# A change to a kernel

A Trainium2 kernel in raw Bass. Each change is traced through the code before it is run; then its result is given, and at the end why.

## The inputs

From the reference program:

~~~python
D_MODEL = 1024
BATCH = 1
SEQ = 256
DEPTH = 2
CONV_CH = D_MODEL // 2
CONV_WIDTH = 31
SB_HEADS = 8
SB_HEAD_DIM = 64
SB_WIDTH = SB_HEADS * SB_HEAD_DIM
Q_BLOCK = 128
EV_IN = 2 * CONV_CH + 3 * SB_WIDTH
EV_OUT_IN = CONV_CH + SB_WIDTH
LRU_WIDTH = D_MODEL
LRU_BLOCKS = 8
LRU_BLOCK_SIZE = LRU_WIDTH // LRU_BLOCKS
LRU_CONV_WIDTH = 4
LRU_C = 8.0
N_GROUPS = 4
EXPERTS_PER_GROUP = 4
N_EXPERTS = N_GROUPS * EXPERTS_PER_GROUP
TOP_K = 2
GROUP_SCORE_K = 2
D_FF_EXPERT = 512
MOE_BLOCK = 128
N_EVEN = (DEPTH + 1) // 2
N_ODD = DEPTH // 2
EPS = 1e-6
GRID_W = 64
CTX_LEN = 256
HEAD_DIM = 64
BLOCK = 128
WINDOW = 128
A_HEADS = 4
A_KV_HEADS = 2
B_HEADS = 4
B_KV_HEADS = 2
C_HEADS = 8
C_Q_RANK = 256
C_KV_RANK = 128
C_NOPE_DIM = 64
C_ROPE_DIM = 32
C_V_DIM = 64
D_MIX = (A_HEADS + B_HEADS) * HEAD_DIM + C_HEADS * C_V_DIM
D_FF = 4 * D_MODEL
ROPE_THETA = 10000.0
NORM_EPS = 1e-6
NEG_INF = -1e30
DEEPNORM_ALPHA = (2 * DEPTH) ** 0.25
DEEPNORM_BETA = (8 * DEPTH) ** -0.25
def setup_inputs(seed=0):
    out = dict(first_inputs(seed))
    for name, value in second_inputs(seed + 1).items():
        if name != "x":
            out[name + "_2"] = value
    return out
def setup_inputs(seed=0):
    import zlib
    import numpy as np
    out = dict(_drawn_inputs(seed))
    spreads = {}
    factors = {'ev_dw_b': 3.266,
     'ev_ln_g': 3.429,
     'ev_ln_b': 5.492,
     'ev_q_g': 2.865,
     'ev_k_g': 4.342,
     'od_conv_b': 2.675,
     'od_rg_b': 8.0,
     'od_ig_b': 4.665,
     'ctx_2': 6.501,
     'c_ctx_2': 2.748,
     'b_mod_2': 7.107,
     'sink_a_2': 64.0,
     'q_norm_b_2': 8.0,
     'k_norm_b_2': 8.0,
     'mla_q_norm_2': 8.0,
     'mla_kv_norm_2': 8.0,
     'w_uq_2': 5.377,
     'w_uk_2': 5.838}
    for name, (base, spread) in spreads.items():
        noise = np.random.default_rng([zlib.crc32(name.encode()), seed]).standard_normal(out[name].shape)
        drawn = base * np.exp(spread * noise) if base else spread * noise
        out[name] = __import__('jax').numpy.asarray(drawn.astype(out[name].dtype))
    for name, factor in factors.items():
        out[name] = (out[name] * factor).astype(out[name].dtype)
    return out
~~~

## The kernel

This version passes the check below. Parts that the changes do not touch are left out, as marked.

~~~python
import math
from contextlib import ExitStack
import numpy as np
import concourse.bass as bass
from concourse import mybir
P = 128
CW = 2048
NSLOT = 10
NCHUNK = 24 * 4 + 14 + 13 + 2 * 96 + 2 * 44
CAP = 64
EPS = 1e-6
ALPHA = 4.0 ** 0.25
PARAMS = [
    ("c", 8), ("c2", 8), ("cc2", 8), ("mod_b0", 48), ("mod_b1", 48), ("b_mod0", 48), ("b_mod1", 48),
    ("mixg0", 8), ("mixg1", 8), ("ffng0", 8), ("ffng1", 8), ("dww", 124), ("dwb", 4), ("lng", 4), ("lnb", 4),
    ("evq", 1), ("evk", 1), ("odw", 32), ("odb", 8), ("rgb", 8), ("igb", 8), ("lam", 8),
    ("qn0", 1), ("qn1", 1), ("kn0", 1), ("kn1", 1), ("mq0", 2), ("mq1", 2), ("mkv0", 1), ("mkv1", 1),
    ("l1g0", 8), ("l1g1", 8), ("l1b0", 8), ("l1b1", 8), ("l2g0", 8), ("l2g1", 8), ("l2b0", 8), ("l2b1", 8),
    ("rb", 16), ("sink0", 4), ("sink1", 4), ("rw", 128),
]
POFF = {}
_o = 0
# ... lines 23 to 25 left out
NPAR = _o
CONSTS = [("ident", 128), ("ones", 128), ("blk64", 128), ("ntri", 128), ("nones", 128), ("strict", 128),
          ("iota", 256), ("win0", 128), ("win1", 128), ("rot64", 128), ("rot32", 128), ("lt", 16),
          ("cos64", 256), ("sin64", 256), ("cos32", 256), ("sin32", 256)]
COFF = {}
# ... lines 31 to 34 left out
NCON = _o
def constants():
    c = np.zeros((P, NCON), np.float32)
    def put(name, a):
        o, w = COFF[name]
        c[:a.shape[0], o:o + a.shape[1]] = a
# ... lines 41 to 66 left out
    def angles(dim):
        n = dim // 4
        inv = np.power(np.float32(10000.0), -np.arange(n, dtype=np.float32) / np.float32(n)).astype(np.float32)
        t = np.arange(256)
        row, col = (t // 64).astype(np.float32), (t % 64).astype(np.float32)
        return np.concatenate([row[:, None] * inv, col[:, None] * inv], axis=1)
# ... lines 73 to 81 left out
    def __init__(self, sem, val):
        self.sem, self.val = sem, val
class Queue:
    def __init__(self, sem):
        self.sem, self.n, self.q, self.last, self.pending = sem, 0, [], None, []
    def __call__(self, fn, *after, sig=True):
        self.q.append((self.pending + list(after), fn, sig))
        self.pending = []
        if sig:
            self.n += 1
            self.last = Tok(self.sem, self.n)
            return self.last
    def emit(self, eng):
        self.regs = None
        self.run(eng, self.q, {})
    def run(self, eng, items, seen):
        def wait(after):
            for t in after:
                if t is None:
                    continue
                if isinstance(t, (list, tuple)):
                    wait(t)
                elif seen.get(t.sem.name, 0) < t.val:
                    eng.wait_ge(t.sem, t.val)
                    seen[t.sem.name] = t.val
# ... lines 107 to 109 left out
                if self.regs is None:
                    self.regs = [eng.alloc_register(f"n{i}_{self.sem.name}") for i in range(16)]
                for i in range(0, 16, 4):
                    eng.reg_load(self.regs[i:i + 4], item.ap[0:1, i:i + 4])
            elif isinstance(item, Above):
                with eng.If_lt(self.regs[item.reg], item.limit + 1):
                    eng.drain().then_inc(self.sem, item.n)
                with eng.Else():
                    self.run(eng, item.items, dict(seen))
            else:
                after, fn, sig = item
                wait(after)
                ins = fn(eng)
                if sig:
                    ins.then_inc(self.sem, 1)
class Load:
    def __init__(self, ap, after):
        self.ap, self.after = ap, after
class Above:
    def __init__(self, reg, limit, items, n):
        self.reg, self.limit, self.items, self.n = reg, limit, items, n
class Slot:
    def __init__(self, t):
        self.t, self.free = t, []
class Turn:
    def __init__(self, slots):
        self.slots, self.i = slots, -1
    def take(self):
        self.i = (self.i + 1) % len(self.slots)
        return self.slots[self.i]
def build(nc, d):
    F32 = mybir.dt.float32
    ALU = mybir.AluOpType
    ACT = mybir.ActivationFunctionType
    AX = mybir.AxisListType
    MUL, ADD, MAX, MIN, SUB = ALU.mult, ALU.add, ALU.max, ALU.min, ALU.subtract
    plan = []
    with ExitStack() as ctx:
        def sb(name, n):
            return ctx.enter_context(nc.sbuf_tensor(name, [P, n], F32))
        ring = sb("ring", NSLOT * CW)
        XXt = sb("XX", 8 * 512)
        HHt = sb("HH", 8 * 512)
        par = sb("par", NPAR)
        con = sb("con", NCON)
        modt = [sb(f"modt{i}", 96) for i in range(2)]
        cnt = ctx.enter_context(nc.sbuf_tensor("cnt", [P, 16], mybir.dt.int32))
        m1t = sb("m1t", 32)
        condt = sb("condt", 24)
        small = sb("small", 256)
        WORK = 20480
        work = sb("work", WORK)
        bank = [ctx.enter_context(nc.psum_tensor(f"bank{i}", [P, 512], F32)) for i in range(8)]
        slot_sem = [ctx.enter_context(nc.semaphore(f"s_slot{i}")) for i in range(NSLOT)]
        s_ctx = ctx.enter_context(nc.semaphore("s_ctx"))
        s_in = ctx.enter_context(nc.semaphore("s_in"))
        s_out = ctx.enter_context(nc.semaphore("s_out"))
        T = Queue(ctx.enter_context(nc.semaphore("s_pe")))
        V = Queue(ctx.enter_context(nc.semaphore("s_dve")))
        A = Queue(ctx.enter_context(nc.semaphore("s_act")))
        G = Queue(ctx.enter_context(nc.semaphore("s_pool")))
        XX = XXt[:, :].rearrange("p (k n) -> p k n", k=8)
        HH = HHt[:, :].rearrange("p (k n) -> p k n", k=8)
        def par_(name, i=0, n=1, rows=slice(0, P)):
            o, w = POFF[name]
            return par[rows, o + i:o + i + n]
        def con_(name, rows=slice(0, P), a=0, b=None):
            o, w = COFF[name]
            return con[rows, o + a:o + (w if b is None else b)]
        def tt(E, out, a, b, op, *after):
            return E(lambda e: e.tensor_tensor(out, a, b, op), *after)
        def ts(E, out, a, s1, s2, op0, op1, *after):
            if s2 is None:
                return E(lambda e: e.tensor_scalar(out, a, s1, None, op0), *after)
            return E(lambda e: e.tensor_scalar(out, a, s1, s2, op0, op1), *after)
        def stt(out, a, s, b, op0, op1, *after):
            return V(lambda e: e.scalar_tensor_tensor(out=out, in0=a, scalar=s, in1=b, op0=op0, op1=op1), *after)
        def cp(E, out, a, *after):
            return E(lambda e: e.tensor_copy(out, a), *after)
        def act(out, a, f, *after, scale=1.0, bias=0.0, accum=None):
            if accum is None:
                return A(lambda e: e.activation(out, a, f, bias=bias, scale=scale), *after)
            return A(lambda e: e.activation(out, a, f, bias=bias, scale=scale, accum_out=accum), *after)
        def mm(out, l, r, start, stop, *after, sig=False, skip=False):
            return T(lambda e: e.matmul(out, l, r, start=start, stop=stop, skip_group_check=skip), *after, sig=sig)
        def mms(out, pairs, *after):
            for i, (l, r) in enumerate(pairs):
                t = mm(out, l, r, i == 0, i == len(pairs) - 1, *(after if i == 0 else ()), sig=i == len(pairs) - 1)
            return t
        def tp(out, a, *after, sig=False):
            n = a.shape[0]
            return T(lambda e: e.transpose(out, a, con_("ident", slice(0, n), 0, n)), *after, sig=sig)
        def vrecip(out, a, *after):
            return V(lambda e: e.reciprocal(out, a), *after)
        def join():
            qs = (T, V, A, G)
            ends = [q.last for q in qs]
            for q in qs:
                q.pending = [t for t in ends if t is not None]
        def bc(ap, n):
            return ap.unsqueeze(1).broadcast_to([ap.shape[0], n, ap.shape[1]])
        class Chunk:
            def __init__(self, i):
                self.slot, self.released = i % NSLOT, None
                self.ready = Tok(slot_sem[self.slot], 16 * (i // NSLOT + 1))
                self.t = ring[:, self.slot * CW:(self.slot + 1) * CW]
            def view(self, k):
                return self.t.rearrange("p (k n) -> p k n", k=k)
        chunks = []
        def chunk(*key):
            plan.append(key)
            chunks.append(Chunk(len(chunks)))
            return chunks[-1]
        def above(reg, limit, body, slots):
            frees = [list(s.free) for s in slots]
            qs = (T, V, A)
            held = [(q.q, q.n) for q in qs]
            assert not any(q.pending for q in qs)
            for q in qs:
                q.q = []
            body()
            for q, (items, n) in zip(qs, held):
                if q.n > n:
                    items.append(Above(reg, limit, q.q, q.n - n))
                    q.last = Tok(q.sem, q.n)
                q.q = items
            for s, f in zip(slots, frees):
                s.free = f + list(s.free)
        banks = Turn([Slot(b) for b in bank])
        class Modulation:
            def __init__(self, which, l, conds, parts, bias, out, acc, banks):
                n = len(conds)
                self.acc, self.banks = [Slot(a) for a in acc], banks
                self.mod = modt[out][:, 0:48 * n].rearrange("p (j n) -> p j n", n=n)
                self.ends = []
                self.gen = self.parts(which, l, conds, parts, bias)
            def step(self, n=1):
                for _ in range(n):
                    next(self.gen, None)
            def end(self):
                for _ in self.gen:
                    pass
                return self.mod, self.ends
            def parts(self, which, l, conds, parts, bias):
                acc = self.acc
                for g in range(3):
                    on = [i for i in range(len(conds)) if g < parts[i]]
                    for k in range(8):
                        ck = chunk(which, l, k, g)
                        for i in on:
                            a, c = acc[i], conds[i][:, k:k + 1]
                            w = ck.view(8)
                            if k == 0:
                                t = ts(V, a.t, w, c, None, MUL, None, ck.ready, a.free, t_c)
                            else:
                                t = stt(a.t, w, c, a.t, MUL, ADD, ck.ready, a.end)
                            a.end = t
                        ck.released = t
                        yield
                    b = self.banks.take()
                    free = list(b.free)
                    for i in on:
                        for j in range(16):
                            t = mm(b.t[:, 16 * i + j:16 * i + j + 1], acc[i].t[:, j // 2, P * (j % 2):P * (j % 2) + P],
                                   con_("ones", b=1), True, True, acc[i].end, free, t_in, sig=j == 15)
                        acc[i].free = [t]
                        free = [tt(V, self.mod[:, 16 * g:16 * g + 16, i], b.t[:, 16 * i:16 * i + 16],
                                   par_(bias, 16 * g, 16), ADD, t)]
                        self.ends += free
                    b.free = free
                    yield
        loads = [(par[:, :], d["par"]), (con[:, :], d["con"]), (XX[:, :, 0:256], d["xT"])]
        t_in, t_ctx = Tok(s_in, 16 * len(loads)), Tok(s_ctx, 16)
        o = POFF["c"][0]
        t_c = act(condt[:, :], par[:, o:o + 24], ACT.Silu, t_in)
        cond1 = [condt[:, 0:8]]
        cond2 = [condt[:, 8:16], condt[:, 16:24]]
        sqw = work[:, 0:2048].rearrange("p (k n) -> p k n", k=8)
        rst = work[:, 2048:2304]
        std = work[:, 2304:2560]
        MW = 2560
        def rms_mod(x, gname, mod, s0, t_mod, t_x):
            ta = stt(m1t[:, 0:8], mod[:, s0 + 8:s0 + 16, 0], 1.0, par_(gname, 0, 8), ADD, MUL, t_mod)
            tq = tt(V, sqw, x, x, MUL, t_x)
            b = bank[0]
            t = mms(b[:, 0:256], [(con_("ones"), sqw[:, k, :]) for k in range(8)], tq)
            t = act(std, b[:, 0:256], ACT.Sqrt, t, scale=1.0 / 1024, bias=EPS)
            t = vrecip(rst, std, t)
            t = tt(V, sqw, x, bc(rst, 8), MUL, t)
            ends = []
            for k in range(8):
                ends.append(ts(V, HH[:, k, 0:256], sqw[:, k, :], m1t[:, k:k + 1], mod[:, s0 + k, 0:1], MUL, ADD, t, ta))
            return ends
        X1 = XX[:, :, 0:256]
        H1 = HH[:, :, 0:256]
        O1 = HH[:, :, 256:512]
        def moe(l, mod, t_h, which, ml, conds, parts, bias, out):
            w = [MW]
            def wk(n):
                w[0] += n
                return work[:, w[0] - n:w[0]]
            bR = bank[0]
            rw = par_("rw", 0, 128).rearrange("p (k e) -> p k e", k=8)
            for t2 in range(2):
                t = mms(bR[:, 16 * t2:16 * t2 + 16], [(H1[:, k, P * t2:P * t2 + P], rw[:, k, :]) for k in range(8)], t_h)
            sc, bi, top, sel, gate, mask, pq = [wk(32) for _ in range(7)]
            c1, c2 = wk(128), wk(128)
            gs, gsel, den, rden = wk(8), wk(8), wk(2), wk(2)
            g4 = lambda ap: ap.rearrange("p (g e) -> p g e", e=4)
            ge = lambda ap: ap.rearrange("p (g e f) -> p g e f", e=4, f=4)
            lt = con_("lt").rearrange("p (e f) -> p e f", e=4)
            def rank_below(out, v, n, lim, t):
                a = v.unsqueeze(2).broadcast_to([P, n, 4, 4])
                b = v.unsqueeze(3).broadcast_to([P, n, 4, 4])
                x1, x2 = ge(c1[:, 0:16 * n]), ge(c2[:, 0:16 * n])
                ta = tt(V, x1, a, b, ALU.is_gt, t)
                tb = tt(V, x2, a, b, ALU.is_equal, t)
                tb = tt(V, x2, x2, lt.unsqueeze(1).broadcast_to([P, n, 4, 4]), MUL, tb)
                tb = tt(V, x1, x1, x2, ADD, ta, tb)
                tb = V(lambda e: e.tensor_reduce(out, x1, AX.X, ADD), tb)
                return ts(V, out, out, float(lim), None, ALU.is_lt, None, tb)
            t_s = act(sc, bR[:, 0:32], ACT.Sigmoid, t)
            t_b = tt(V, bi.rearrange("p (a e) -> p a e", a=2), sc.rearrange("p (a e) -> p a e", a=2), bc(par_("rb", 0, 16), 2), ADD, t_s)
            t_t = rank_below(g4(top), g4(bi), 8, 2, t_b)
            t = tt(V, sel, bi, top, MUL, t_t)
            t = V(lambda e: e.tensor_reduce(gs, g4(sel), AX.X, ADD), t)
            t_g = rank_below(g4(gsel), g4(gs), 2, 1, t)
            t_m = tt(V, g4(mask), g4(top), gsel.unsqueeze(2).broadcast_to([P, 8, 4]), MUL, t_g)
            t = tt(V, sel, mask, sc, MUL, t_m)
            t = V(lambda e: e.tensor_reduce(den, sel.rearrange("p (a e) -> p a e", a=2), AX.X, ADD), t)
            t = vrecip(rden, den, t)
            t = tt(V, gate.rearrange("p (a e) -> p a e", a=2), sel.rearrange("p (a e) -> p a e", a=2),
                   rden.unsqueeze(2).broadcast_to([P, 2, 16]), MUL, t)
            t_gate = t
            bP = bank[1]
            mm(bP[:, 0:16], con_("strict"), mask[:, 0:16], True, True, t_m)
            mms(bP[:, 16:32], [(con_("strict"), mask[:, 16:32]), (con_("ones"), mask[:, 0:16])])
            t = mms(bP[:, 32:48], [(con_("ones"), mask[:, 0:16]), (con_("ones"), mask[:, 16:32])])
            t_pq = stt(pq, bP[:, 0:32], 1.0, mask, ADD, MUL, t)
            t_n = cp(V, cnt[0:1, :], bP[0:1, 32:48], t)
            for q in (T, V, A):
                q.q.append(Load(cnt, t_n))
            Pm = wk(2048).rearrange("p (a e c) -> p a e c", a=2, c=CAP)
            Pg = wk(2048).rearrange("p (a e c) -> p a e c", a=2, c=CAP)
            f3 = lambda ap: ap.rearrange("p a e c -> p (a e) c")
            t_P = tt(V, f3(Pm), bc(con_("iota", b=CAP), 32), pq.unsqueeze(2).broadcast_to([P, 32, CAP]), ALU.is_equal, t_pq)
            t_Pg = tt(V, f3(Pg), f3(Pm), gate.unsqueeze(2).broadcast_to([P, 32, CAP]), MUL, t_P, t_gate)
            rows = work[:, 0:2048].rearrange("p (a n) -> p a n", a=2)
            Y = [bank[4 + i // 2][:, 256 * (i % 2):256 * (i % 2) + 256] for i in range(8)]
            bs = Turn([Slot(bank[i]) for i in range(4)])
            for s in bs.slots:
                s.free = [t_s, t_pq, t_n]
            t_rows = []
            for a in range(2):
                for h in range(2):
                    b = bs.take()
                    for k in range(4):
                        t = tp(b.t[:, P * k:P * k + P], H1[:, 4 * h + k, P * a:P * a + P], b.free, t_h, sig=k == 3)
                    o_ = rows[:, a, 512 * h:512 * h + 512]
                    t_rows.append(act(o_, b.t[:, :], ACT.Copy, t) if h else cp(V, o_, b.t[:, :], t))
                    b.free = [t_rows[-1]]
            t_z = [V(lambda e, i=i: e.memset(bank[4 + i][:, :], 0.0)) for i in range(4)]
            xg = [Slot(wk(1024).rearrange("p (k c) -> p k c", k=8)) for _ in range(2)]
            ygT = [Slot(wk(1024).rearrange("p (k c) -> p k c", k=8)) for _ in range(2)]
            yg = [Slot(wk(1024)) for _ in range(2)]
            PT = [Slot(wk(256)) for _ in range(2)]
            ab = [Slot(wk(256).rearrange("p (m c) -> p m c", m=4)) for _ in range(2)]
            sl = Turn([Slot(wk(256)) for _ in range(2)])
            Px = Slot(wk(128).rearrange("p (a c) -> p a c", a=2))
            xx = Slot(wk(512).rearrange("p (k c) -> p k c", k=8))
            xs = Slot(wk(256))
            xa = [[Slot(wk(256).rearrange("p (m c) -> p m c", m=4)) for _ in range(3)] for _ in range(2)]
            xT_ = Slot(wk(512).rearrange("p (k c) -> p k c", k=8))
            xy = Slot(wk(1024))
            xP = Slot(wk(256))
            wts, tok = {}, {}
            def gather(p):
                x = xg[p % 2]
                tok["xg", p] = []
                for h in range(2):
                    b = bs.take()
                    for k in range(4):
                        o_ = 4 * h + k
                        t = mms(b.t[:, P * k:P * k + P],
                                [(rows[:, a, P * o_:P * o_ + P], Pm[:, a, 2 * p:2 * p + 2, :].rearrange("p e c -> p (e c)")) for a in range(2)],
                                b.free, t_rows, t_P)
                    o_ = x.t[:, 4 * h:4 * h + 4, :]
                    pv = b.t[:, :].rearrange("p (k c) -> p k c", k=4)
                    te = act(o_, pv, ACT.Copy, t, x.free) if h else cp(V, o_, pv, t, x.free)
                    b.free = [te]
                    tok["xg", p].append(te)
            def spread(p):
                b = bs.take()
                for a in range(2):
                    t = tp(b.t[:, P * a:P * a + P], Pg[:, a, 2 * p:2 * p + 2, :].rearrange("p e c -> p (e c)"), b.free, t_Pg, sig=a == 1)
                te = act(PT[p % 2].t, b.t[:, 0:256], ACT.Copy, t, PT[p % 2].free)
                b.free = [te]
                tok["PT", p] = te
            def up(v1, v3, x, tx, ready):
                b = bs.take()
                for j in range(2):
                    for n, v in enumerate((v1[j], v3[j])):
                        for m in range(2):
                            o_ = 256 * n + CAP * (2 * j + m)
                            t = mms(b.t[:, o_:o_ + CAP], [(v[:, k, P * m:P * m + P], x[:, k, :]) for k in range(8)],
                                    ready[j][n], b.free, tx)
                return b, t
            def swiglu(b, t, s, dst):
                te = act(s.t, b.t[:, 0:256], ACT.Silu, t, s.free)
                te = tt(V, dst.t, s.t.rearrange("p (m c) -> p m c", m=4), b.t[:, 256:512].rearrange("p (m c) -> p m c", m=4),
                        MUL, te, dst.free)
                s.free = b.free = [te]
                return te
            def down(v2, x, tx, ready):
                b = bs.take()
                for o_ in range(8):
                    t = mms(b.t[:, CAP * o_:CAP * o_ + CAP],
                            [(v2[o_ // 4][:, f, P * (o_ % 4):P * (o_ % 4) + P], x[:, f, :]) for f in range(4)],
                            ready[o_ // 4], b.free, tx)
                return b, t
            def more(e, body):
                def second():
                    body(1)
                    above(e, 2 * CAP, lambda: (body(2), body(3)), bs.slots)
                above(e, CAP, second, bs.slots)
            def pick(e, r, gated):
                for a in range(2):
                    i = 16 * a + e
                    io = con_("iota", a=CAP * r, b=CAP * r + CAP)
                    if gated:
                        t = ts(V, Px.t[:, a, :], io, pq[:, i:i + 1], gate[:, i:i + 1], ALU.is_equal, MUL, Px.free)
                    else:
                        t = ts(V, Px.t[:, a, :], io, pq[:, i:i + 1], None, ALU.is_equal, None, Px.free)
                return t
            def h_part(e):
                x = xg[(e // 2) % 2]
                c = slice(CAP * (e % 2), CAP * (e % 2) + CAP)
                cks = [chunk(n, l, e, j) for j in range(2) for n in ("w1", "w3")]
                v1, v3 = [cks[0].view(8), cks[2].view(8)], [cks[1].view(8), cks[3].view(8)]
                b, t = up(v1, v3, x.t[:, :, c], tok["xg", e // 2], [[cks[0].ready, cks[1].ready], [cks[2].ready, cks[3].ready]])
                x.free = [t]
                tok["a", e] = swiglu(b, t, sl.take(), ab[e % 2])
                def body(r):
                    tp_ = pick(e, r, False)
                    b = bs.take()
                    for k in range(8):
                        t = mms(b.t[:, CAP * k:CAP * k + CAP], [(rows[:, a, P * k:P * k + P], Px.t[:, a, :]) for a in range(2)], b.free, tp_)
                    Px.free = [t]
                    te = act(xx.t, b.t[:, :].rearrange("p (k c) -> p k c", k=8), ACT.Copy, t, xx.free)
                    b.free = [te]
                    b, t = up(v1, v3, xx.t, te, [[None, None]] * 2)
                    xx.free = [t]
                    tok["x", e, r] = swiglu(b, t, xs, xa[e % 2][r - 1])
                more(e, body)
                for ck in cks:
                    ck.released = Tok(T.sem, T.n)
            def w2_part(e):
                cks = [chunk("w2", l, e, j) for j in range(2)]
                v2 = [ck.view(4) for ck in cks]
                b, t = down(v2, ab[e % 2].t, tok["a", e], [ck.ready for ck in cks])
                ab[e % 2].free = [t]
                y = ygT[(e // 2) % 2]
                c = slice(CAP * (e % 2), CAP * (e % 2) + CAP)
                te = cp(V, y.t[:, :, c], b.t[:, :].rearrange("p (k c) -> p k c", k=8), t, y.free)
                b.free = [te]
                tok["y", e] = te
                def body(r):
                    t = pick(e, r, True)
                    b = bs.take()
                    for a in range(2):
                        t = tp(b.t[0:CAP, P * a:P * a + P], Px.t[:, a, :], b.free, t, sig=a == 1)
                    Px.free = [t]
                    tP = act(xP.t[0:CAP, :], b.t[0:CAP, 0:256], ACT.Copy, t, xP.free)
                    b.free = [tP]
                    b, t = down(v2, xa[e % 2][r - 1].t, tok["x", e, r], [None, None])
                    xa[e % 2][r - 1].free = [t]
                    te = cp(V, xT_.t, b.t[:, :].rearrange("p (k c) -> p k c", k=8), t, xT_.free)
                    b.free = [te]
                    ty = []
                    for h in range(2):
                        b = bs.take()
                        for k in range(4):
                            t = tp(b.t[0:CAP, P * k:P * k + P], xT_.t[:, 4 * h + k, :], te, b.free, sig=k == 3)
                        ty.append(cp(V, xy.t[0:CAP, 512 * h:512 * h + 512], b.t[0:CAP, :], t, xy.free))
                        b.free = [ty[-1]]
                    xT_.free = [t]
                    for o_ in range(8):
                        t = mm(Y[o_], xy.t[0:CAP, P * o_:P * o_ + P], xP.t[0:CAP, :], False, False, tP, ty, t_z, sig=o_ == 7, skip=True)
                    xy.free = xP.free = [t]
                more(e, body)
                for ck in cks:
                    ck.released = Tok(T.sem, T.n)
            def turn(p):
                y = ygT[p % 2]
                tok["yg", p] = []
                for h in range(2):
                    b = bs.take()
                    for k in range(4):
                        t = tp(b.t[:, P * k:P * k + P], y.t[:, 4 * h + k, :], tok["y", 2 * p], tok["y", 2 * p + 1], b.free, sig=k == 3)
                    o_ = yg[p % 2].t[:, 512 * h:512 * h + 512]
                    te = act(o_, b.t[:, :], ACT.Copy, t, yg[p % 2].free) if h else cp(V, o_, b.t[:, :], t, yg[p % 2].free)
                    b.free = [te]
                    tok["yg", p].append(te)
                y.free = [t]
            def scatter(p):
                for o_ in range(8):
                    t = mm(Y[o_], yg[p % 2].t[:, P * o_:P * o_ + P], PT[p % 2].t, False, p == 7, tok["yg", p], tok["PT", p], t_z,
                           sig=o_ == 7, skip=True)
                yg[p % 2].free = PT[p % 2].free = [t]
                return t
            bg = Modulation(which, ml, conds, parts, bias, out, [HH[:, :, 256:512], XX[:, :, 256:512]], bs)
            gather(0)
            spread(0)
            for p in range(9):
                if p < 8:
                    bg.step(2)
                if p < 8:
                    h_part(2 * p)
                if p > 0:
                    turn(p - 1)
                if p < 8:
                    h_part(2 * p + 1)
                    w2_part(2 * p)
                if p > 0:
                    t_y = scatter(p - 1)
                if p < 7:
                    gather(p + 1)
                    spread(p + 1)
                if p < 8:
                    bg.step(2)
                    w2_part(2 * p + 1)
            nxt = bg.end()
            ends = []
            for o_ in range(8):
                ends.append(stt(X1[:, o_, :], Y[o_], mod[:, 40 + o_, 0:1], X1[:, o_, :], MUL, ADD, t_y))
            return ends, nxt
        def even(mod, t_h):
            w = [MW]
            def wk(n):
                w[0] += n
                return work[:, w[0] - n:w[0]]
            up = wk(4 * 286).rearrange("p (c n) -> p c n", c=4)
            cv = wk(1024).rearrange("p (c n) -> p c n", c=4)
            qT = wk(1024).rearrange("p (c n) -> p c n", c=4)
            kT = wk(1024).rearrange("p (c n) -> p c n", c=4)
            vt = wk(1024).rearrange("p (c n) -> p c n", c=2)
            sg = wk(1024).rearrange("p (c n) -> p c n", c=4)
            t0 = V(lambda e: e.memset(up[:, :, 0:30], 0.0))
            bs = Turn([Slot(b) for b in bank[0:7]])
            val = []
            t_u = []
            for j in range(2):
                ck = chunk("evin", j)
                b = bs.take()
                for m in range(2):
                    t = mms(b.t[:, 256 * m:256 * m + 256], [(ck.view(8)[:, k, P * m:P * m + P], H1[:, k, :]) for k in range(8)],
                            ck.ready, b.free, t_h)
                ck.released = t
                val.append((b, t))
            for j in range(2):
                ck = chunk("evin", 2 + j)
                b = bs.take()
                for m in range(2):
                    t = mms(b.t[:, 256 * m:256 * m + 256], [(ck.view(8)[:, k, P * m:P * m + P], H1[:, k, :]) for k in range(8)],
                            ck.ready, b.free)
                ck.released = t
                ta = act(sg[:, 2 * j:2 * j + 2, :], b.t[:, :].rearrange("p (m n) -> p m n", m=2), ACT.Sigmoid, t)
                b.free = [ta]
                vb, tv = val[j]
                tu = tt(V, up[:, 2 * j:2 * j + 2, 30:286], sg[:, 2 * j:2 * j + 2, :],
                        vb.t[:, :].rearrange("p (m n) -> p m n", m=2), MUL, ta, tv)
                vb.free = [tu]
                t_u.append(tu)
            t_cv = [None] * 4
            gp = Turn([Slot(wk(256)) for _ in range(2)])
            def taps(c, a, z):
                for j in range(a, z):
                    xin = up[:, c, j:j + 256]
                    wj = par_("dww", 31 * c + j)
                    if c == 3 and j == 0:
                        t_cv[c] = ts(G, cv[:, c, :], xin, wj, par_("dwb", c), MUL, ADD, t_u[c // 2], t0)
                    elif c == 3:
                        g = gp.take()
                        t = ts(G, g.t, xin, wj, 0.0, MUL, ADD, g.free)
                        t_cv[c] = tt(G, cv[:, c, :], cv[:, c, :], g.t, ADD, t, t_cv[c])
                        g.free = [t_cv[c]]
                    elif j == 0:
                        t_cv[c] = ts(V, cv[:, c, :], xin, wj, par_("dwb", c), MUL, ADD, t_u[c // 2], t0)
                    else:
                        t_cv[c] = stt(cv[:, c, :], xin, wj, cv[:, c, :], MUL, ADD, t_cv[c])
            gq = small[:, 0:1]
            t_gq = ts(V, gq, par_("evq"), 0.125, None, MUL, None, t_in)
            t_qk = {}
            sq = [sqw[:, 0:2, :], sqw[:, 2:4, :]]
            rs = [sqw[:, 4:6, :], sqw[:, 6:8, :]]
            use = [[], []]
            for n, (dst, gain) in enumerate(((qT, gq), (kT, par_("evk")))):
                for j in range(2):
                    i = (2 * n + j) % 2
                    ck = chunk("evin", 4 + 2 * n + j)
                    b = bs.take()
                    for m in range(2):
                        t = mms(b.t[:, 256 * m:256 * m + 256],
                                [(ck.view(8)[:, k, P * m:P * m + P], H1[:, k, :]) for k in range(8)], ck.ready, b.free)
                    ck.released = t
                    pv = b.t[:, :].rearrange("p (m n) -> p m n", m=2)
                    ta = act(sq[i], pv, ACT.Square, t, use[i])
                    b2 = bs.take()
                    t2 = mms(b2.t[:, :], [(con_("blk64"), sq[i].rearrange("p m n -> p (m n)"))], ta, b2.free)
                    ta = act(rs[i], b2.t[:, :].rearrange("p (m n) -> p m n", m=2), ACT.Sqrt, t2, use[i], scale=1.0 / 64, bias=EPS)
                    b2.free = [ta]
                    tv = vrecip(sq[i], rs[i], ta, t2)
                    tv = stt(dst[:, 2 * j:2 * j + 2, :], pv, gain, sq[i], MUL, MUL, tv, t_gq)
                    b.free = [tv]
                    use[i] = [tv]
                    t_qk[n, j] = tv
                    for c in range(4):
                        taps(c, 4 * (2 * n + j), 4 * (2 * n + j) + 4)
            t_v = []
            for j in range(2):
                ck = chunk("evin", 8 + j)
                b = bs.take()
                for t2 in range(2):
                    t = mms(b.t[:, 256 * t2:256 * t2 + 256],
                            [(H1[:, k, P * t2:P * t2 + P], ck.view(8)[:, k, :]) for k in range(8)], ck.ready, b.free)
                ck.released = t
                ta = act(vt[:, :, 256 * j:256 * j + 256], b.t[:, :].rearrange("p (m n) -> p m n", m=2), ACT.Copy, t)
                b.free = [ta]
                t_v.append(ta)
                for c in range(4):
                    taps(c, 16 + 4 * j, 20 + 4 * j)
            free = [f for s in bs.slots for f in s.free]
            zb = Turn([Slot(bank[i]) for i in range(3)])
            bb = Turn([Slot(bank[i]) for i in (3, 4)])
            ob = Turn([Slot(bank[i]) for i in (5, 6)])
            for s in zb.slots + bb.slots + ob.slots:
                s.free = free
            az = Turn([Slot(wk(384)) for _ in range(2)])
            sp = Turn([Slot(wk(384)) for _ in range(2)])
            wt = Turn([Slot(wk(384)) for _ in range(2)])
            st = con_("strict")
            two = lambda ap: ap.rearrange("p (a n) -> p a n", n=128)[:, 0:3:2, :]
            S_, B_ = {}, {}
            o_end = [None]
            pair = {}
            for i in range(10):
                if i < 8:
                    c, r = i // 2, slice(64 * (i % 2), 64 * (i % 2) + 64)
                    z = zb.take()
                    mm(z.t[:, 0:256], kT[r, c, 0:128], qT[r, c, :], True, True, z.free, t_qk[0, c // 2], t_qk[1, c // 2])
                    t = mm(z.t[:, 256:384], kT[r, c, 128:256], qT[r, c, 128:256], True, True, sig=True)
                    a, s = az.take(), sp.take()
                    ta = act(a.t, z.t[:, 0:384], ACT.Abs, t, a.free)
                    ta = act(a.t, a.t, ACT.Exp, ta, scale=-1.0)
                    ta = act(a.t, a.t, ACT.Ln, ta, bias=1.0)
                    tv = stt(s.t, z.t[:, 0:384], 0.0, a.t, MAX, ADD, ta, s.free)
                    a.free = z.free = [tv]
                    tv = tt(V, two(s.t), two(s.t), bc(st, 2), MUL, tv)
                    S_[i] = (s, tv)
                    for c in range(4):
                        taps(c, 24 + i, min(31, 25 + i))
                if 1 <= i <= 8:
                    h = i - 1
                    c, r = h // 2, slice(64 * (h % 2), 64 * (h % 2) + 64)
                    s, ts_ = S_[h]
                    b = bb.take()
                    mm(b.t[:, 0:256], kT[r, c, 0:128], qT[r, c, :], True, False, b.free, skip=True)
                    mm(b.t[:, 0:256], con_("ntri"), s.t[:, 0:256], False, False, ts_, skip=True)
                    mm(b.t[:, 128:256], con_("nones"), s.t[:, 256:384], False, False, skip=True)
                    mm(b.t[:, 256:384], kT[r, c, 128:256], qT[r, c, 128:256], False, False, skip=True)
                    t = mm(b.t[:, 256:384], con_("ntri"), s.t[:, 256:384], False, True, sig=True, skip=True)
                    s.free = [t]
                    x = wt.take()
                    tv = ts(V, x.t, b.t[:, 0:384], 0.0, None, MIN, None, t, x.free)
                    b.free = [tv]
                    ta = act(x.t, x.t, ACT.Exp, tv)
                    tv = tt(V, two(x.t), two(x.t), bc(st, 2), MUL, ta)
# ... lines 687 to 717 left out
        def project_out(name, src, mod, t_src):
            ends = []
            bs = Turn([Slot(b) for b in bank[0:7]])
            for j in range(4):
                ck = chunk(name, j)
                b = bs.take()
                for m in range(2):
# ... lines 725 to 733 left out
        def odd(mod, t_h):
            w = [MW]
            def wk(n):
                w[0] += n
                return work[:, w[0] - n:w[0]]
# ... lines 739 to 764 left out
            def half(j):
                ck = chunk("odin", j)
                b = bs.take()
                for m in range(2):
# ... lines 769 to 785 left out
            for j in range(4, 8):
                half(j)
            ck = chunk("rgig")
            vw = ck.view(16)
            t_r, t_i = [], []
# ... lines 791 to 815 left out
        def mix2(l, mod, t_mod, t_x):
            last = l == 1
            w = [0]
            def wk(n):
                w[0] += n
                return work[:, w[0] - n:w[0]]
            def wt_(k, n):
                return wk(k * n).rearrange("p (k n) -> p k n", k=k)
            NQ = 256 if last else 512
# ... lines 825 to 839 left out
            def proj(ck, cols, n, off=0, rows=None):
                b = bs.take()
                wv = ck.view(8)
                dst = (b.t[:, 0:n] if rows is None else b.t[rows, 0:n])
                return b, mms(dst, [(wv[:, k, cols], HH[:, k, 0:n]) for k in range(8)], ck.ready, b.free, t_h)
            def rope64(q, t_q, out_free=None):
                b = bs.take()
                t = mms(b.t[:, 0:256], [(con_("rot64"), q[:, 0:256])], t_q, b.free)
                ta = tt(V, t1[:, 0:256], q[:, 0:256], con_("cos64"), MUL, t_q, scr[0])
                tb = tt(V, t2_[:, 0:256], b.t[:, 0:256], con_("sin64"), MUL, t, scr[0])
                b.free = [tb]
                tc = tt(V, q[:, 0:256], t1[:, 0:256], t2_[:, 0:256], ADD, ta, tb, t)
                scr[0] = [tc]
                return tc
            scr = [[]]
            def head_norm(b, t, dst, gain, n, t_gain=None):
                ta = act(sq[:, 0:n], b.t[:, 0:n], ACT.Square, t, scr[0])
                b2 = bs.take()
                tm = mms(b2.t[:, 0:n], [(con_("blk64"), sq[:, 0:n])], ta, b2.free)
                ta = act(sq[:, 512:512 + n], b2.t[:, 0:n], ACT.Sqrt, tm, scale=1.0 / 64, bias=EPS)
                b2.free = [ta]
                tv = vrecip(sq[:, 0:n], sq[:, 512:512 + n], ta)
                tv = stt(dst[:, 0:n], b.t[:, 0:n], gain, sq[:, 0:n], MUL, MUL, tv, t_gain)
                b.free = [tv]
                scr[0] = [tv]
                return tv
            def values(ck, cols, dst):
                b = bs.take()
                wv = ck.view(8)
                for i in range(4):
                    t = mms(b.t[:, P * i:P * i + P], [(HH[:, k, P * i:P * i + P], wv[:, k, cols]) for k in range(8)],
                            ck.ready, b.free, t_h)
                ta = act(dst, b.t[:, :].rearrange("p (i n) -> p i n", i=4), ACT.Copy, t)
                b.free = [ta]
                return t, ta
            def qcols(i):
                return lambda wv, k: wv[:, k, P * i:P * i + P]
            gq = small[:, 0:1]
            t_gq = ts(V, gq, par_(f"qn{l}"), 0.125, None, MUL, None, t_in)
            tq_a, tq_b = [], []
            ck = chunk("win", l, 0)
            for i in range(2):
                b = bs.take()
# ... lines 883 to 886 left out
            ck.released = t
            ck = chunk("win", l, 1)
            b, t = proj(ck, slice(0, P), 512)
            ta = act(kA, b.t[:, :], ACT.Copy, t)
            b.free = [ta]
            tk_a = rope64(kA, ta)
            ck.released, tv_a = values(ck, slice(P, 2 * P), vA)
            ck = chunk("win", l, 2)
            for i in range(2):
                b = bs.take()
# ... lines 897 to 899 left out
            ck.released = t
            ck = chunk("win", l, 3)
            b, t = proj(ck, slice(0, P), 512)
            tn = head_norm(b, t, kB, par_(f"kn{l}"), 512)
            tk_b = rope64(kB, tn)
            ck.released, tv_b = values(ck, slice(P, 2 * P), vB)
            ck = chunk("win", l, 4)
            cb = []
            for i in range(2):
# ... lines 909 to 923 left out
            scr[0] = t_cq
            ck = chunk("win", l, 5)
            b, t = proj(ck, slice(0, P), 512)
            ta = act(sq[:, 0:512], b.t[:, :], ACT.Square, t, scr[0])
# ... lines 928 to 935 left out
            R = slice(64, 96)
# ... lines 937 to 947 left out
            t_kr = cp(G, kC[R, :, :], bc(kr[R, :], 8), tb)
            ck = chunk("uq", l)
            wv = ck.t[:, 0:1536].rearrange("p (k n) -> p k n", k=2)
            t_q = []
# ... lines 952 to 958 left out
            for h in range(0, 8, 2):
# ... lines 960 to 969 left out
                tq_c[h] = tq_c[h + 1] = td
            ck = chunk("ukv", l)
            tk_c, tv_c = [], []
            for h in range(8):
# ... lines 974 to 986 left out
            O = HH
# ... lines 988 to 1005 left out
            N = len(units)
            SM, PT = {}, {}
# ... lines 1008 to 1115 left out
        def gated(dst, src, mod, j, n, ends, t, tmp_slot):
            s = tmp_slot.take()
            ta = []
            for q in range(n // 256):
                c = slice(256 * q, 256 * q + 256)
                ta.append(act(s.t[:, c], src[:, c], ACT.Copy, t, s.free, scale=mod[:, j, q:q + 1]))
            tv = stt(dst[:, 0:n], dst[:, 0:n], ALPHA, s.t[:, 0:n], MUL, ADD, ta)
            s.free = [tv]
            ends.append(tv)
            return ta
        def layer2(l, t_x, mod, t_mod, bg):
# ... lines 1127 to 1133 left out
            for j in range(4):
                ck = chunk("wout", l, j)
                for m in range(2):
                    b = bs.take()
# ... lines 1138 to 1150 left out
            F = work[:, 0:8192].rearrange("p (f n) -> p f n", f=16)
# ... lines 1152 to 1156 left out
            for f in range(2):
                t_f = []
                for j in range(8):
                    ck = chunk("fc1", l, 8 * f + j)
                    for m in range(2):
                        b = bs.take()
# ... lines 1163 to 1169 left out
                    ck.released = t
                    bg.step()
                for o_ in range(8):
                    ck = chunk("fc2", l, f, o_)
                    v = ck.view(16)
                    b = bs.take()
# ... lines 1176 to 1181 left out
                    else:
# ... lines 1183 to 1186 left out
                        s.free = [ends[-1]]
                    bg.step()
                t_f2 = t
            join()
# ... lines 1191 to 1213 left out
        join()
        bg = Modulation("mod2", 1, cond2, [3, 1], "b_mod1", 1, wacc, Turn([Slot(bank[7])]))
        t_x = layer2(0, [t_x, t_ctx], mod, t_mod, bg)
        mod, t_mod = bg.end()
        t_x = layer2(1, t_x, mod, t_mod, bg)
        assert len(plan) == NCHUNK
        block = ctx.enter_context(nc.Block())
# ... lines 1221 to 1237 left out
        def _(pe):
            T.emit(pe)
        @block.vector
        def _(dve):
            V.emit(dve)
        @block.scalar
        def _(a):
            A.emit(a)
        @block.gpsimd
        def _(pool):
            G.emit(pool)
    return plan
def lay_out(x, plan):
    f = lambda a: np.asarray(a)
    def cols(a):
        a = f(a).reshape(-1, P)
        return a.T
    def tiles(w, c0, c1):
        w = w[:, c0:c1]
        return w.reshape(-1, P, w.shape[1]).transpose(1, 0, 2)
    X = {k: f(v) for k, v in x.items()}
# ... lines 1259 to 1303 left out
    def put(name, a):
        o, w = POFF[name]
        par[:, o:o + w] = a
# ... lines 1307 to 1340 left out
def kernel(**inputs):
# ... lines 1342 to 1347 left out
    d = {n: nc.dram_tensor(f"in_{n}_dram", s, f32, kind="ExternalInput").ap() for n, s in shapes.items()}
    d["out"] = nc.dram_tensor("out_0_dram", (P, 8, 256), f32, kind="ExternalOutput").ap()
# ... lines 1350 to 1355 left out
~~~

## The check

Each version is built for the chip and then run in the instruction-level simulator with its race detector on. The run must end, and the outputs must be finite and agree with the reference within bounds. A version can fail by a data race, a semaphore race, a deadlock, NaN or inf, wrong values, a read of memory that it has not written, or a refusal by the build. The simulator fills memory that was never written with NaN and refuses most reads of bytes that still belong to an earlier tile.

## Change 1, to the kernel above

~~~diff
--- before.py
+++ after.py
@@ -254,8 +254,12 @@
                 acc = self.acc
                 for g in range(3):
                     on = [i for i in range(len(conds)) if g < parts[i]]
+                    nxt = chunk(which, l, 0, g)
+                    yield
                     for k in range(8):
-                        ck = chunk(which, l, k, g)
+                        ck = nxt
+                        if k < 7:
+                            nxt = chunk(which, l, k + 1, g)
                         for i in on:
                             a, c = acc[i], conds[i][:, k:k + 1]
                             w = ck.view(8)
@@ -266,6 +270,7 @@
                             a.end = t
                         ck.released = t
                         yield
+                    yield
                     b = self.banks.take()
                     free = list(b.free)
                     for i in on:
@@ -522,13 +527,14 @@
             spread(0)
             for p in range(9):
                 if p < 8:
-                    bg.step(2)
-                if p < 8:
+                    bg.step()
                     h_part(2 * p)
+                    bg.step()
                 if p > 0:
                     turn(p - 1)
                 if p < 8:
                     h_part(2 * p + 1)
+                    bg.step()
                     w2_part(2 * p)
                 if p > 0:
                     t_y = scatter(p - 1)
@@ -536,8 +542,9 @@
                     gather(p + 1)
                     spread(p + 1)
                 if p < 8:
-                    bg.step(2)
+                    bg.step()
                     w2_part(2 * p + 1)
+                    bg.step(p % 2)
             nxt = bg.end()
             ends = []
             for o_ in range(8):
~~~

### Trace

1. The diff, hunk by hunk.
- Hunk 1 (`parts`): `nxt = chunk(which, l, 0, g)` and a `yield` now precede the k loop. In the loop `ck = nxt`, and `chunk(which, l, k + 1, g)` is taken for k < 7. It touches the plan order, the ring slots `i % 10` and `slot_sem`.
- Hunk 2: an extra `yield` between the k loop and `self.banks.take()`. It touches the accumulators, one bank and `self.mod`.
- Hunk 3 (`moe`): `bg.step(2)` becomes `bg.step()`, `h_part(2 * p)`, `bg.step()`, and another step follows `h_part(2 * p + 1)`.
- Hunk 4: one step before `w2_part(2 * p + 1)` and `bg.step(p % 2)` after it.

2. Chunk count. For each g one chunk comes before the loop and seven come from k = 0..6. That is 8 per g, 24 per Modulation and 96 for four, which matches `24 * 4` in `NCHUNK`. At k = 7 `ck` is the chunk with key 7 and nothing more is taken. The keys are the same set in another order. `assert len(plan) == NCHUNK` holds. How `lay_out` packs by plan is left out, but the function receives the plan as built.

3. First trips of the generator. Call 1 takes chunk (0,g=0) and yields with no instruction emitted. Call 2 takes chunk 1, then queues `ts(V, a.t, w, c, None, MUL, None, ck.ready, a.free, t_c)` on chunk 0. Call 3 takes chunk 2 and queues the `stt` on chunk 1. Call 9 uses chunk 7, call 10 reaches the extra yield, and call 11 emits the 16 matmuls per condition and the `tt` into `self.mod`. A g therefore takes 11 calls against 9 before, and three take 33 against 27.

4. Does `moe` supply 33 calls before `bg.end()`? Even p gives four calls and odd p gives five, so eight trips give 36. After p = 6 the total is 31, and in p = 7 the second step is call 33. The generator finishes inside the loop, and `end()` collects `self.ends` with nothing left to emit.

5. Can a chunk taken early block the ring? Chunk i + 10 shares the slot of chunk i and can be loaded only after `ck.released`. The issuing lines are left out; `Chunk` fixes `i % NSLOT` and `16 * (i // NSLOT + 1)`. A hang needs at least ten chunks taken between the taking of chunk i and its V use, with V or T waiting on the tenth.
- First to second step of a p: four chunks from `h_part(2p)`.
- Second to third: four from `h_part(2p+1)`.
- Third to fourth: two from `w2_part(2p)`.
- Fourth to the next: two from `w2_part(2p+1)`, and none between the optional step and the next p.

6. Numbers for p = 0, counted from the start of this Modulation. Call 1 takes relative chunk 0, `h_part(0)` takes 1..4, and call 2 takes 5 and uses 0. `h_part(1)` takes 6..9, and call 3 takes 10 and uses 5. Chunk 10 reuses chunk 0's slot, and chunk 0 is released by the V instruction of call 2, which precedes every wait on chunk 10 in program order. `w2_part(0)` takes 11 and 12, which need 1 and 2 back; both are released by T at the end of `h_part(0)`. Call 4 takes 13 and uses 10, and `w2_part(1)` takes 14 and 15, needing 4 and 5, released in `h_part(0)` and call 3. The longest hold is four foreign chunks, so program order remains a valid execution order. Possible deadlock closes here.

7. A middle trip, at the turn of g. The k = 7 call takes no chunk, the extra yield takes none, and the matmul call takes none. The next g's call takes its chunk 0 only. At most one Modulation chunk waits across a step boundary, so the bound of step 6 also holds for p = 3 or p = 7.

8. Could `slot_sem` be met by a different load? V waits `16 * (i // 10 + 1)`, and the reload of that slot belongs to chunk i + 10, ordered after `ck.released = t`. That t is the last V operation over `on`, and earlier ones are earlier V instructions on the same strict FIFO. The value in `seen` only rises, and V takes its chunks in rising index. The Trainium skill says a DMA has landed only at its full 16; each wait asks for a multiple of 16.

9. Accumulators. The acc buffers in `moe` are `HH[:, :, 256:512]` and `XX[:, :, 256:512]`. Their first write moves from before `h_part(0)` to after it, so it runs later on V than before. At k = 0 of the next g the `ts` waits `a.free`, the token of the last matmul reading that acc. The matmuls wait `acc[i].end`. The extra yield only puts more work between the last `stt` and the matmul; no other printed line in `moe` writes those halves. The overwrite suspicion ends there.

10. Banks. `self.banks` is `bs`, over banks 0 to 3. Is a bank ever taken while another part still holds it open? At each step position `h_part`, `w2_part`, `gather` and `spread` have all set `b.free`. The new position before `turn` follows `more`, whose `above` merges the old free tokens into `s.free`. The Modulation copies `b.free`, its matmuls wait it, and it leaves the `tt` token behind. Condition 1's matmuls wait condition 0's `tt`, so PE and DVE do not meet in the bank.

11. Conditional code. No step sits inside `body`, so `Above` holds no Modulation instruction, and the `q.n - n` increments of both arms are unaffected. The generator is Python state only; `pending` of T, V and A is empty wherever `above` is called in `moe`.

12. `layer2`. The printed lines give 8 + 8 steps for each f, 32 in all; whether the `wout` loop steps too is left out. With 32, call 32 stops at the extra yield of g = 2, and call 33 runs from `bg.end()` after the `join()`. Does layer 1 meet that late group? It reads `wacc` on T and bank 7 on V, and its `tt` waits for those matmuls. V is strict FIFO, so later V writes follow the read. Work that needs `t_mod = self.ends` also follows. An ACT or PE instruction of layer 1 that needs neither would matter only if it touched `wacc` or bank 7; the `wacc` lines and the start of `mix2` are left out. No printed line shows such an access. Between steps there one `fc1` or `fc2` chunk is taken, well under ten.

13. A Modulation run straight through by `end()` holds two chunks at most, using k while k + 1 is already taken, so ten slots suffice.

14. Weighing. Names and shapes of the instructions are unchanged; plan order and queue position move, and with them ring slots and banks. The riskiest new access is the early-taken ring slot held across `h_part`, closed by the four-chunk bound against ten slots and by `ck.released = t`. The residual doubt is the late last group in `layer2`, bounded by the `tt` waiting on its matmuls. The forecast is that the version passes.

Verdict before the run: it passes the check (chance of passing: 88 in 100).

### Result

The version passed the check.

## Why change 1 passed

A near version deadlocked:

~~~text
DeadlockException: Deadlock detected!
simulate(): machine quiescent with 41 timeline(s) still parked — deadlock:
  core 0 I-202: parked on SemWait { wait: SyncWait { sync_type: semaphore, id: 114, ant_name: Some("s_dve"), wait_mode: sem_ge_imm, wait_value: Some(369), wait_reg: None }, receive_overhead_ns: 0 }
  core 0 I-23595: parked on SemWait { wait: SyncWait { sync_type: semaphore, id: 115, ant_name: Some("s_act"), wait_mode: sem_ge_imm, wait_value: Some(116), wait_reg: None }, receive_overhead_ns: 7 }
[cut]
~~~

From that version to this one:

~~~diff
--- before.py
+++ after.py
@@ -253,14 +253,12 @@
             def parts(self, which, l, conds, parts, bias):
                 acc = self.acc
-                order = [(g, k) for g in range(3) for k in range(8)]
-                ahead = [chunk(which, l, k, g) for g, k in order[:2]]
-                yield
                 for g in range(3):
                     on = [i for i in range(len(conds)) if g < parts[i]]
+                    nxt = chunk(which, l, 0, g)
+                    yield
                     for k in range(8):
-                        ck = ahead.pop(0)
-                        if 8 * g + k + 2 < 24:
-                            g_, k_ = order[8 * g + k + 2]
-                            ahead.append(chunk(which, l, k_, g_))
+                        ck = nxt
+                        if k < 7:
+                            nxt = chunk(which, l, k + 1, g)
                         for i in on:
                             a, c = acc[i], conds[i][:, k:k + 1]
~~~

The weak point is a modulation chunk held in the ten-slot ring while expert chunks are taken. Chunk i + 10 can load only after `ck.released` of chunk i; that the two share a slot comes from `i % NSLOT`.

Here `nxt = chunk(which, l, 0, g)` followed by `yield` starts each group, and `if k < 7:` stops lookahead at its end. No chunk crosses the accumulator reduction, and a hold spans one step gap with at most four expert chunks.

The near version took `order[8 * g + k + 2]` across groups. With the same step positions, its ninth modulation chunk was taken at call 8, at the end of p = 1, and used only at call 12. After it came two chunks from `w2_part(3)`, one more lookahead chunk, four from `h_part(4)` and four from `h_part(5)`: eleven. The tenth, the third of `h_part(5)`, needs the held slot. T stalls there, V stalls in that `swiglu`, and the V instruction that would release the slot stands behind it.

The message gives a deadlock with I-202 parked on `s_dve` at 369, likely the load waiting for that release. It does not name the chunk.

On a chip. No chip run of this version is shown, and a pass in the simulator leaves that open.

The trace in hindsight. The forecast was right. Steps 5 to 7 decided it: at most four foreign chunks per gap, and no chunk taken on the k = 7, extra-yield or matmul calls. Recounted: 33 calls needed, 36 offered, 31 after p = 6, finished on the second step of p = 7; chunks 0 to 15 of the first trip agree. 

Step 12 rested partly on left-out `layer2`, `wacc` and `mix2` lines; step 2 left `lay_out`'s packing open, and step 5 left the load-issuing lines open. The pass settles these for the simulated run: no late access to `wacc` or bank 7 raced, the reordered plan gave right values, and the loads did not block. Step 7 found the very group boundary at which the near version held its chunks.

To carry over. When a change takes ring chunks ahead of use in a generator interleaved with other consumers, count every chunk taken between each early take and its release, including across yields that consume none, such as the end of a group. If the chunk that reuses its slot is needed earlier in the program order than the release, the queues can lock.
